# A change to a kernel

A Trainium2 kernel in Tile for eight cores. Each change is traced through the code before it is run; then its result is given, and at the end why.

## The inputs

From the reference program:

~~~python
D_MODEL = 1024
BATCH = 1
SEQ = 1024
DEPTH = 1
HEAD_DIM = 64
H_GROUP = D_MODEL // 128
W_GROUP = H_GROUP * HEAD_DIM
N_GROUPS = 3
D_MIX = N_GROUPS * W_GROUP
D_IN = N_GROUPS * 4 * W_GROUP + H_GROUP
CHUNK = 64
N_LEFT_CHUNKS = 8
BAND = (N_LEFT_CHUNKS + 1) * CHUNK
REL_CLIP = 128
Q_BLOCK = 128
EPS = 1e-6
kernel_name = "hymba_style_sb_chunk_fox_hybrid"
_drawn_inputs = setup_float32
def setup_float32(seed: int = 0) -> dict:
    key = jax.random.key(0)
    ks = jax.random.split(key, 10)
    f32 = jnp.float32
    x = jax.random.normal(ks[0], (BATCH, SEQ, D_MODEL), f32)
    norm_g = 1.0 + 0.02 * jax.random.normal(ks[1], (DEPTH, D_MODEL), f32)
    w_in = jax.random.normal(ks[2], (DEPTH, D_MODEL, D_IN), f32) * D_MODEL ** -0.5
    b_forget = 3.0 + 0.5 * jax.random.normal(ks[3], (DEPTH, H_GROUP), f32)
    q_norm_ch = 1.0 + 0.02 * jax.random.normal(ks[4], (DEPTH, HEAD_DIM), f32)
    k_norm_ch = 1.0 + 0.02 * jax.random.normal(ks[5], (DEPTH, HEAD_DIM), f32)
    q_norm_fox = 1.0 + 0.02 * jax.random.normal(ks[6], (DEPTH, HEAD_DIM), f32)
    k_norm_fox = 1.0 + 0.02 * jax.random.normal(ks[7], (DEPTH, HEAD_DIM), f32)
    rel_bias = 0.5 * jax.random.normal(ks[8], (DEPTH, H_GROUP, 2 * REL_CLIP + 1), f32)
    w_out = jax.random.normal(ks[9], (DEPTH, D_MIX, D_MODEL), f32) * D_MIX ** -0.5
    return {"x": x, "norm_g": norm_g, "w_in": w_in, "b_forget": b_forget,
            "q_norm_ch": q_norm_ch, "k_norm_ch": k_norm_ch,
            "q_norm_fox": q_norm_fox, "k_norm_fox": k_norm_fox,
            "rel_bias": rel_bias, "w_out": w_out}
def setup_float32(seed=0):
    import zlib
    import numpy as np
    out = dict(_drawn_inputs(seed))
    spreads = {}
    factors = {'norm_g': 6.671,
     'q_norm_ch': 8.0,
     'k_norm_ch': 8.0,
     'q_norm_fox': 8.0,
     'k_norm_fox': 8.0,
     'rel_bias': 3.834}
    for name, (base, spread) in spreads.items():
        noise = np.random.default_rng([zlib.crc32(name.encode()), seed]).standard_normal(out[name].shape)
        drawn = base * np.exp(spread * noise) if base else spread * noise
        out[name] = __import__('jax').numpy.asarray(drawn.astype(out[name].dtype))
    for name, factor in factors.items():
        out[name] = (out[name] * factor).astype(out[name].dtype)
    return out
def setup_inputs():
    return {k: jnp.asarray(v).astype(jnp.bfloat16) for k, v in setup_float32(0).items()}
~~~

## The kernel

This version passes the check below.

~~~python
import concourse.bass as bass
import concourse.tile as tile
from concourse import mybir
from concourse import replica_groups as rgs
BF = mybir.dt.bfloat16
FH = mybir.dt.float16
F32 = mybir.dt.float32
ALU = mybir.AluOpType
ACT = mybir.ActivationFunctionType
AX = mybir.AxisListType
NEG = -1.0e30
def input_shard_spec():
    return {}
def kernel(tc, ins, outs):
    nc = tc.nc
    x, w_in, w_out = ins["x"], ins["w_in"], ins["w_out"]
    out = outs[0]
    pid = nc.partition_id()
    S, D, NB = 1024, 1024, 8
    import contextlib
    with contextlib.ExitStack() as ctx:
        ctx.enter_context(nc.allow_non_contiguous_dma(reason="small strided parameter loads"))
        const = ctx.enter_context(tc.tile_pool(name="const", bufs=1))
        work = ctx.enter_context(tc.tile_pool(name="work", bufs=2))
        ps = ctx.enter_context(tc.tile_pool(name="ps", bufs=6, space=bass.MemoryType.PSUM))
        dram = ctx.enter_context(tc.tile_pool(name="dram", bufs=1, space=bass.MemoryType.DRAM))
        ET = mybir.EngineType
        MAN = {ET.Activation, ET.DVE, ET.PE, ET.Pool}
        ctx.enter_context(tc.manual_schedule(engines=MAN))
        def pst():
            return ps.tile([128, 512], F32, name="ps")
        def ptt(dt):
            return ps.tile([128, 1024], dt, name="pt", tag="pt", bufs=2)
        xall = const.tile([128, NB, D], BF, name="xall")
        xn = [xall[:, b, :] for b in range(NB)]
        wq = const.tile([128, 8, 129], BF, name="wq")
        wn = const.tile([128, 8, 256], BF, name="wn")
        wv = const.tile([128, 8, 384], BF, name="wv")
        def load_x(b, eng):
            eng.dma_start(out=xn[b], in_=x[0, b * 128:(b + 1) * 128, :])
        def load_w(dst, sec, n):
            col = pid * n + sec * 512
            nc.sync.dma_start(out=dst, in_=w_in[0, :, bass.ds(col, n)].rearrange("(k p) c -> p k c", p=128))
        gcol_b = const.tile([128, 8], BF, name="gcol_b")
        rb = const.tile([1, 257], BF, name="rb")
        load_x(0, nc.scalar)
        nc.scalar.dma_start(out=gcol_b[:], in_=ins["norm_g"][0, :].rearrange("(k p) -> p k", p=128))
        load_x(1, nc.scalar)
        load_x(2, nc.scalar)
        load_w(wq[:, :, 0:64], 0, 64)
        load_w(wq[:, :, 64:128], 1, 64)
        load_w(wq[:, :, 128:129], 12, 1)
        bfg_b = const.tile([128, 1], BF, name="bfg_b")
        nc.sync.dma_start(out=bfg_b[:], in_=ins["b_forget"][0:1, bass.ds(pid, 1)].to_broadcast([128, 1]))
        for b in range(3, 8):
            load_x(b, nc.sync)
        nc.sync.dma_start(out=rb[:], in_=ins["rel_bias"][0, bass.ds(pid, 1), :])
        for j, sec in enumerate((4, 5, 8, 9)):
            load_w(wn[:, :, 64 * j:64 * j + 64], sec, 64)
        gn_b = const.tile([128, 3], BF, name="gn_b")
        colv = lambda a: ins[a][0, :].rearrange("(p o) -> p o", o=1)
        nc.sync.dma_start(out=gn_b[0:64, 0:1], in_=colv("q_norm_ch"))
        nc.sync.dma_start(out=gn_b[64:128, 0:1], in_=colv("k_norm_ch"))
        nc.sync.dma_start(out=gn_b[0:64, 1:2], in_=colv("q_norm_fox"))
        nc.sync.dma_start(out=gn_b[0:64, 2:3], in_=colv("k_norm_fox"))
        for g in range(3):
            load_w(wv[:, :, 64 * g:64 * g + 64], 4 * g + 2, 64)
        for g in range(3):
            load_w(wv[:, :, 192 + 64 * g:192 + 64 * g + 64], 4 * g + 3, 64)
        def tri(name, dt, val_on, val_off, op, base, cm, step):
            t = const.tile([128, 128], dt, name=name)
            nc.gpsimd.memset(t[:], val_on)
            nc.gpsimd.affine_select(out=t[:], in_=t[:], pattern=[[step, 128]], compare_op=op,
                                    fill=val_off, base=base, channel_multiplier=cm)
            return t
        idb = tri("idb", BF, 1.0, 0.0, ALU.is_equal, 0, 1, -1)
        mhalf = const.tile([128, 4], F32, name="mhalf")
        nc.gpsimd.memset(mhalf[:], -0.5)
        warm = const.tile([128, 512], BF, name="warm")
        nc.vector.memset(warm[:], 0.0)
        idh = const.tile([128, 128], FH, name="idh")
        nc.vector.tensor_copy(idh[:], idb[:])
        gcol = const.tile([128, 8], F32, name="gcol")
        for _ in range(7):
            p = pst()
            nc.tensor.matmul(p[:], warm[:, 0:128], warm[:], start=True, stop=True)
        hT = const.tile([128, 8, S], BF, name="hT")
        ss = const.tile([128, 8], F32, name="ss")
        rr = const.tile([128, 8], F32, name="rr")
        rh = const.tile([128, 8], F32, name="rh")
        e64 = const.tile([128, 8], F32, name="e64")
        ms = const.tile([128, 8], F32, name="ms")
        def stats(b):
            sq = work.tile([128, D], BF, name="sqx")
            c = slice(b, b + 1)
            nc.scalar.activation(sq[:], xn[b], ACT.Square, accum_out=ss[:, c])
        def stats1(b):
            c = slice(b, b + 1)
            nc.gpsimd.tensor_scalar(ms[:, c], ss[:, c], 1.0 / D, 1e-6, op0=ALU.mult, op1=ALU.add)
            nc.gpsimd.tensor_tensor(rr[:, c], ms[:, c], mhalf[:, 0:1], op=ALU.pow)
        def stats2():
            nc.gpsimd.tensor_scalar(e64[:], ms[:], 64e-6, None, op0=ALU.mult)
            nc.gpsimd.tensor_scalar(rh[:], rr[:], 0.5, None, op0=ALU.mult)
        def xT(b):
            p = ptt(BF)
            for k in range(8):
                nc.tensor.transpose(p[:, k * 128:(k + 1) * 128], xn[b][:, k * 128:(k + 1) * 128], idb[:])
            nc.vector.tensor_copy(hT[:, :, b * 128:(b + 1) * 128], p[:].rearrange("p (k t) -> p k t", k=8))
        wqs = const.tile([128, 8, 129], FH, name="wqs")
        wns = const.tile([128, 8, 256], FH, name="wns")
        wvs = const.tile([128, 8, 384], FH, name="wvs")
        def scale_w(dst, src, ks=range(8), eng=None):
            for k in ks:
                if eng is None:
                    nc.vector.tensor_scalar(dst[:, k, :], src[:, k, :], gcol[:, k:k + 1], None, op0=ALU.mult)
                else:
                    eng.activation(dst[:, k, :], src[:, k, :], ACT.Copy, scale=gcol[:, k:k + 1])
        qk = {n: const.tile([66, S], FH, name=n) for n in ("qS", "kS", "qC", "kC", "qF", "kF")}
        qS, kS, qC, kC, qF, kF = (qk[n] for n in ("qS", "kS", "qC", "kC", "qF", "kF"))
        nS = const.tile([128, 8, 130], FH, name="nS")
        fl = const.tile([128, 8], F32, name="fl")
        bfg = const.tile([128, 1], F32, name="bfg")
        vv = const.tile([128, 8, 3, 64], BF, name="vv")
        sg = const.tile([128, 8, 192], F32, name="sg")
        def proj_sb(b):
            p = pst()
            for k in range(8):
                nc.tensor.matmul(p[:, 0:129], hT[:, k, b * 128:(b + 1) * 128], wqs[:, k, :],
                                 start=(k == 0), stop=(k == 7))
            nc.vector.tensor_scalar(nS[:, b, 0:129], p[:, 0:129], rr[:, b:b + 1], None, op0=ALU.mult)
        def sb_T(b):
            pt = pst()
            pv_ = pt[:].bitcast(FH) if hasattr(pt[:], "bitcast") else pt[:]
            for j in range(2):
                nc.tensor.transpose(pv_[:, j * 128:(j + 1) * 128], nS[:, b + j, 0:128], idh[:])
            cs = slice(b * 128, (b + 2) * 128)
            nc.vector.tensor_scalar(qS[0:64, cs], pv_[0:64, 0:256], -0.125, None, op0=ALU.mult)
            nc.scalar.activation(kS[0:64, cs], pv_[64:128, 0:256], ACT.Copy)
        pre = const.tile([128, 8], F32, name="fpre")
        zero8 = const.tile([128, 8], F32, name="zero8")
        def fox_scan():
            nc.scalar.activation(fl[:], nS[:, :, 128], ACT.Softplus, scale=-1.0, bias=bfg[:])
            nc.vector.memset(pre[:, 0:1], 0.0)
            nc.vector.tensor_tensor_scan(pre[:, 1:8], fl[:, 0:7], zero8[:, 0:7], 0.0, op0=ALU.add, op1=ALU.add)
        def fox_cum():
            p = pst()
            nc.tensor.matmul(p[:, 0:8], ucum[:], fl[:], start=True, stop=False)
            nc.tensor.matmul(p[:, 0:8], onesf[:], pre[:], start=False, stop=True)
            nc.vector.tensor_copy(nn[:, :, 256], p[:, 0:8])
            nc.vector.tensor_tensor(nn[:, :, 257], p[:, 0:8], nn[:, :, 256], op=ALU.subtract)
        st = {}
        nn = const.tile([128, 8, 258], FH, name="nn")
        def proj_norm(b):
            p = pst()
            for k in range(8):
                nc.tensor.matmul(p[:, 0:256], hT[:, k, b * 128:(b + 1) * 128], wns[:, k, :],
                                 start=(k == 0), stop=(k == 7))
            sq = work.tile([128, 256], F32, name="sqh")
            nc.scalar.activation(sq[:], p[:, 0:256], ACT.Square)
            st["q", b] = (p, sq)
        def norm_red(b):
            p, sq = st["q", b]
            r = work.tile([128, 8], F32, name="rsh", bufs=4)
            nc.vector.tensor_reduce(r[:, 0:4], sq[:].rearrange("p (g c) -> p g c", g=4), axis=AX.X, op=ALU.add)
            nc.gpsimd.tensor_scalar(r[:, 4:8], r[:, 0:4], e64[:, b:b + 1], None, op0=ALU.add)
            nc.gpsimd.tensor_tensor(r[:, 4:8], r[:, 4:8], mhalf[:], op=ALU.pow)
            st["n", b] = (p, r)
        def norm_mul(b):
            p, r = st["n", b]
            n = nn[:, b, :]
            nc.vector.tensor_tensor(n[:, 0:256].rearrange("p (g c) -> p g c", g=4),
                                    p[:, 0:256].rearrange("p (g c) -> p g c", g=4),
                                    r[:, 4:8].unsqueeze(2).to_broadcast([128, 4, 64]), op=ALU.mult)
        pN = {}
        def norm_T(b):
            n = nn[:, b, :]
            j = b % 2
            if j == 0:
                pN[b // 2] = (ptt(FH), ptt(FH))
            pc, pf = pN[b // 2]
            nc.tensor.transpose(pc[:, j * 128:(j + 1) * 128], n[:, 0:128], idh[:])
            nc.tensor.transpose(pf[0:64, j * 128:(j + 1) * 128], n[:, 128:192], idh[:])
            nc.tensor.transpose(pf[0:66, 256 + j * 128:256 + (j + 1) * 128], n[:, 192:258], idh[:])
        def norm_ev(b):
            pc, pf = pN[b // 2]
            cs = slice((b - 1) * 128, (b + 1) * 128)
            nc.scalar.activation(qC[0:64, cs], pc[0:64, 0:256], ACT.Copy, scale=gn[0:64, 0:1])
            nc.scalar.activation(kC[0:64, cs], pc[64:128, 0:256], ACT.Copy, scale=gn[64:128, 0:1])
            nc.vector.tensor_scalar(qF[0:64, cs], pf[0:64, 0:256], gn[0:64, 1:2], None, op0=ALU.mult)
            nc.vector.tensor_scalar(kF[:, cs], pf[0:66, 256:512], gn[0:66, 2:3], None, op0=ALU.mult)
        def proj_v(b):
            p = pst()
            for k in range(8):
                nc.tensor.matmul(p[:, 0:384], hT[:, k, b * 128:(b + 1) * 128], wvs[:, k, :],
                                 start=(k == 0), stop=(k == 7))
            nc.vector.tensor_scalar(vv[:, b, :, :].rearrange("p g c -> p (g c)"), p[:, 0:192], rr[:, b:b + 1], None,
                                    op0=ALU.mult)
            gr = work.tile([128, 192], F32, name="gr", bufs=3)
            nc.scalar.activation(gr[:], p[:, 192:384], ACT.Copy, scale=rh[:, b:b + 1])
            st["g", b] = gr
        def gate(b):
            gr = st["g", b]
            th = work.tile([128, 192], F32, name="th")
            nc.scalar.activation(th[:], gr[:], ACT.Tanh)
            nc.vector.scalar_tensor_tensor(sg[:, b, :], th[:], 1.0, gr[:], op0=ALU.add, op1=ALU.mult)
        def c0_of(hf, kb):
            return max(0, kb * 128 - hf * 512)
        nkb = lambda hf: 4 * hf + 4
        lp, wsb = {}, {}
        for hf in range(2):
            lp[hf] = const.tile([128, nkb(hf), 512], FH, name=f"lp{hf}")
            wsb[hf] = const.tile([128, nkb(hf), 512], BF, name=f"wsb{hf}")
        def sb_soft(hf, kb):
            c0 = c0_of(hf, kb)
            p = pst()
            q0 = hf * 512
            nc.tensor.matmul(p[:, c0:512], kS[:, kb * 128:(kb + 1) * 128], qS[:, q0 + c0:q0 + 512],
                             start=True, stop=True)
            nc.scalar.activation(lp[hf][:, kb, c0:512], p[:, c0:512], ACT.Softplus, scale=-1.0)
            if kb >= 4 * hf:
                d = lp[hf][:, kb, c0:c0 + 128]
                nc.gpsimd.affine_select(out=d, in_=d, pattern=[[1, 128]], compare_op=ALU.is_gt,
                                        fill=0.0, base=0, channel_multiplier=-1)
        sufs = {hf: const.tile([128, nkb(hf), 512], FH, name=f"suf{hf}") for hf in range(2)}
        def sb_suf(hf, kb):
            if kb == 0:
                return
            ns = sufs[hf]
            c0 = c0_of(hf, kb)
            if kb == nkb(hf) - 1:
                nc.vector.tensor_copy(ns[:, kb, c0:512], lp[hf][:, kb, c0:512])
            else:
                cp = c0_of(hf, kb + 1)
                nc.vector.tensor_tensor(ns[:, kb, cp:512], ns[:, kb + 1, cp:512], lp[hf][:, kb, cp:512], op=ALU.add)
                if cp > c0:
                    nc.vector.tensor_copy(ns[:, kb, c0:cp], lp[hf][:, kb, c0:cp])
        def sb_w(hf, kb):
            last = kb == nkb(hf) - 1
            c0 = c0_of(hf, kb)
            p = pst()
            q0 = hf * 512
            nc.tensor.matmul(p[:, c0:512], kS[:, kb * 128:(kb + 1) * 128], qS[:, q0 + c0:q0 + 512],
                             start=True, stop=False)
            if kb >= 4 * hf:
                nc.tensor.matmul(p[:, c0:c0 + 128], idb[:], mkq[:], start=False, stop=False)
            nc.tensor.matmul(p[:, c0:512], uinc[:], lp[hf][:, kb, c0:512], start=False, stop=last)
            if not last:
                cp = c0_of(hf, kb + 1)
                nc.tensor.matmul(p[:, cp:512], onesb[:], sufs[hf][:, kb + 1, cp:512], start=False, stop=True)
            nc.scalar.activation(wsb[hf][:, kb, c0:512], p[:, c0:512], ACT.Exp, scale=-1.0)
        def chunks_of(i, fox):
            if fox:
                return [list(range(c, min(c + 4, i + 1))) for c in range(0, i + 1, 4)]
            lo = max(0, i - 4)
            if i - lo == 4:
                return [[lo], list(range(lo + 1, i + 1))]
            return [list(range(lo, i + 1))]
        def att_z(i, fox):
            kt, qt = (kF, qF) if fox else (kC, qC)
            ch = chunks_of(i, fox)
            m = work.tile([128, 4], F32, name="mx", bufs=6)
            tiles = []
            for ci, bl in enumerate(ch):
                n = len(bl) * 128
                p = pst()
                adds = []
                for j, kb in enumerate(bl):
                    d = i - kb
                    cs = slice(j * 128, (j + 1) * 128)
                    if fox:
                        if d == 0:
                            adds.append((cs, idb[:], mc_qk[:]))
                    elif d == 1:
                        adds.append((slice(j * 128, (j + 2) * 128), idh[:], bb[:]))
                    elif d == 0 and j == 0:
                        adds.append((cs, idh[:], bb[:, 128:256]))
                    elif d == 4:
                        adds.append((cs, idb[:], mh4[:]))
                nc.tensor.matmul(p[:, 0:n], qt[:, i * 128:(i + 1) * 128], kt[:, bl[0] * 128:bl[0] * 128 + n],
                                 start=True, stop=not adds)
                for ai, (cs, l, r) in enumerate(adds):
                    nc.tensor.matmul(p[:, cs], l, r, start=False, stop=ai == len(adds) - 1)
                nc.vector.tensor_reduce(m[:, ci:ci + 1], p[:, 0:n], axis=AX.X, op=ALU.max, negate=True)
                tiles.append((p, n))
            if len(ch) == 2:
                nc.vector.tensor_tensor(m[:, 0:1], m[:, 0:1], m[:, 1:2], op=ALU.min)
            st[i, fox] = (m, tiles)
        den = const.tile([128, 8, 2], F32, name="den")
        def att_e(i, fox):
            m, tiles = st[i, fox]
            pr = work.tile([128, 1024], BF, name="pr", bufs=3)
            d = den[:, i, (1 if fox else 0):(2 if fox else 1)]
            o = 0
            for ci, (p, n) in enumerate(tiles):
                acc = d if ci == 0 else m[:, 2:3]
                nc.scalar.activation(pr[:, o:o + n], p[:, 0:n], ACT.Exp, bias=m[:, 0:1], accum_out=acc)
                o += n
            st["e", i, fox] = (pr, o, m, len(tiles))
        def att_t(i, fox):
            pr, o, m, nt = st["e", i, fox]
            d = den[:, i, (1 if fox else 0):(2 if fox else 1)]
            pt = ptt(BF)
            for j in range(o // 128):
                nc.tensor.transpose(pt[:, j * 128:(j + 1) * 128], pr[:, j * 128:(j + 1) * 128], idb[:])
            if nt == 2:
                nc.vector.tensor_tensor(d, d, m[:, 2:3], op=ALU.add)
            nc.vector.reciprocal(d, d)
            pT = work.tile([128, 1024], BF, name="pT", bufs=4)
            if fox:
                nc.vector.tensor_copy(pT[:, 0:o], pt[:, 0:o])
            else:
                nc.scalar.activation(pT[:, 0:o], pt[:, 0:o], ACT.Copy)
            st[i, fox] = pT
        PIECES = [[4, 5], [6, 7], [2, 3], [0, 1]]
        piece_of = {i: (pi, pc.index(i)) for pi, pc in enumerate(PIECES) for i in pc}
        mixed = [const.tile([128, len(pc), 192], BF, name=f"mixed{pi}") for pi, pc in enumerate(PIECES)]
        def pv(i):
            hf = i // 4
            late = i < 3
            if not late:
                for g in range(2):
                    gg = sg[:, i, 64 + 64 * g:128 + 64 * g]
                    nc.gpsimd.tensor_scalar(gg, gg, den[:, i, g:g + 1], None, op0=ALU.mult)
            cs = slice((i - 4 * hf) * 128, (i + 1 - 4 * hf) * 128)
            p = pst()
            for kb in range(i + 1):
                nc.tensor.matmul(p[:, 0:64], wsb[hf][:, kb, cs], vv[:, kb, 0, :], start=(kb == 0), stop=(kb == i))
            for fox in (False, True):
                pT = st[i, fox]
                lo = 0 if fox else max(0, i - 4)
                oc = slice(128, 192) if fox else slice(64, 128)
                for kb in range(lo, i + 1):
                    nc.tensor.matmul(p[:, oc], pT[:, (kb - lo) * 128:(kb - lo + 1) * 128],
                                     vv[:, kb, 2 if fox else 1, :], start=(kb == lo), stop=(kb == i))
            pi, j = piece_of[i]
            if late:
                nc.vector.tensor_tensor(mixed[pi][:, j, 0:64], p[:, 0:64], sg[:, i, 0:64], op=ALU.mult)
                for g in range(2):
                    c = slice(64 + 64 * g, 128 + 64 * g)
                    nc.vector.scalar_tensor_tensor(mixed[pi][:, j, c], p[:, c], den[:, i, g:g + 1], sg[:, i, c],
                                                   op0=ALU.mult, op1=ALU.mult)
            else:
                nc.vector.tensor_tensor(mixed[pi][:, j, :], p[:, 0:192], sg[:, i, :], op=ALU.mult)
        wo = const.tile([128, 12, D], BF, name="wo")
        ng = [8 // len(pc) for pc in PIECES]
        xr = [const.tile([128, 1024 // g], BF, name=f"xr{pi}") for pi, g in enumerate(ng)]
        recv = [const.tile([16 * len(pc), 8, 192], BF, name=f"recv{pi}") for pi, pc in enumerate(PIECES)]
        oall = [xall[:, pc[0]:pc[0] + len(pc), :].rearrange("p a n -> p (a n)").rearrange("p (r f) -> p r f", r=8)
                for pc in PIECES]
        RG = [list(range(8))]
        def late_loads():
            for g in range(3):
                for b2 in range(2):
                    i0 = 3 * b2 + g
                    t0, h = i0 // 2, i0 % 2
                    src = w_out[0, g * 512:(g + 1) * 512, :].rearrange("(a b c) n -> b c a n", b=2, c=64)
                    nc.sync.dma_start(out=wo[h * 64:h * 64 + 64, t0:t0 + 10:3, :], in_=src[b2])
            for pi, pc in enumerate(PIECES):
                w = 1024 // ng[pi]
                n = 16 * len(pc)
                for g in range(ng[pi]):
                    xs = x[0, pc[0] * 128:(pc[-1] + 1) * 128, g * w:(g + 1) * w].rearrange("(m r) f -> r m f", r=8)
                    nc.sync.dma_start(out=xr[pi][g * n:(g + 1) * n, :],
                                      in_=xs[bass.ds(pid, 1)].rearrange("o m f -> (o m) f"))
        cc_ = []
        def open_exchanges():
            cc_.append(ctx.enter_context(tc.collective(
                replica_groups=RG, shared_outs=[r[:] for r in recv] + [xall[:]], sems=2 * len(PIECES))))
        def exchange(pi):
            cc = cc_[0]
            s0 = cc.sems[pi]
            inc = cc.remote_dma_broadcast_einops(recv[pi][:], mixed[pi][:], remote_sem=s0,
                                                 rearrange="R (p S) b f -> S (b p) R f", sizes={"S": 8})
            cc.wait_inc(s0, inc, acquire=[recv[pi][:]])
        mTs = {}
        def out_T(pi):
            M = 16 * len(PIECES[pi])
            rv = recv[pi][:].rearrange("p r f -> p (r f)")
            mTs[pi] = []
            for h in range(2):
                p = ptt(BF)
                mT = const.tile([128, 6, M], BF, name=f"mT{pi}{h}")
                for t in range(6):
                    c = (6 * h + t) * 128
                    nc.tensor.transpose(p[:, t * M:(t + 1) * M], rv[:, c:c + 128], idb[0:M, 0:M])
                if h == 0:
                    nc.vector.tensor_copy(mT[:].rearrange("p t m -> p (t m)"), p[:, 0:6 * M])
                else:
                    nc.scalar.activation(mT[:].rearrange("p t m -> p (t m)"), p[:, 0:6 * M], ACT.Copy)
                mTs[pi].append(mT)
        def out_proj(pi):
            M = 16 * len(PIECES[pi])
            G, W = ng[pi], 1024 // ng[pi]
            ob = const.tile([128, W], BF, name=f"ob{pi}")
            pp = pst()
            for t in range(12):
                for n in range(G):
                    nc.tensor.matmul(pp[M * n:M * n + M, 0:W], mTs[pi][t // 6][:, t % 6, :], wo[:, t, n * W:(n + 1) * W],
                                     start=(t == 0), stop=(t == 11), tile_position=(0, M * n))
            nc.vector.tensor_tensor(ob[:], pp[:, 0:W], xr[pi][:], op=ALU.add)
            return ob
        def gather(pi, ob):
            cc = cc_[0]
            s1 = cc.sems[len(PIECES) + pi]
            for arm in tc.SwitchCoreId([ET.Pool], n=128):
                rank = arm.logical % 8
                base = arm.logical - rank
                phys = [rgs.logical_to_physical_core_id(base + r, arm.node_id_4) for r in range(8)]
                to = rgs.PhysicalAddress.from_phys(phys[0], node_id=arm.node_id_4)
                masks = [rgs.get_dma_mask_from_physical(p, phys[0]) for p in phys]
                cc.remote_dma(oall[pi][:, rank, :], ob[:], remote_sem=s1, pid=to.pnc, routing_id=to.rid,
                              dma_engine_mask=masks[rank])
                if rank == 0:
                    cc.wait_inc(s1, sum(bin(m).count("1") for m in masks), acquire=[oall[pi]])
            pc = PIECES[pi]
            W = 1024 // ng[pi]
            n = 16 * len(pc)
            for g in range(ng[pi]):
                eng = nc.sync if g % 2 == 0 or pi < len(PIECES) - 1 else nc.scalar
                eng.dma_start(out=out[0, pc[0] * 128:(pc[-1] + 1) * 128, g * W:(g + 1) * W]
                              .rearrange("(m r) f -> m r f", r=8),
                              in_=oall[pi][g * n:(g + 1) * n, :, :])
        def ctri(t, val_on, val_off, op, base, cm, step):
            nc.gpsimd.memset(t[:], val_on)
            nc.gpsimd.affine_select(out=t[:], in_=t[:], pattern=[[step, 128]], compare_op=op,
                                    fill=val_off, base=base, channel_multiplier=cm)
        uinc = const.tile([128, 128], FH, name="uinc")
        ucum = const.tile([128, 128], F32, name="ucum")
        onesf = const.tile([128, 128], F32, name="onesf")
        onesb = const.tile([128, 128], FH, name="onesb")
        flip = const.tile([128, 128], FH, name="flip")
        mkq = const.tile([128, 128], BF, name="mkq")
        mc_qk = const.tile([128, 128], BF, name="mc_qk")
        mh4 = const.tile([128, 128], BF, name="mh4")
        gn = const.tile([128, 3], F32, name="gn")
        rbc = const.tile([1, 1], F32, name="rbc")
        ext = const.tile([1, 512], FH, name="ext")
        extd = dram.tile([1, 512], FH, name="extd")
        tt = const.tile([128, 256], FH, name="tt")
        bb = const.tile([128, 256], FH, name="bb")
        nc.vector.memset(ext[:], 0.0)
        for n in ("qS", "kS", "qC", "kC"):
            nc.vector.memset(qk[n][64:66, :], 0.0)
        build = [
            lambda: ctri(uinc, 1.0, 0.0, ALU.is_ge, 0, 1, -1),
            lambda: ctri(ucum, 1.0 / 64, 0.0, ALU.is_ge, 0, -1, 1),
            lambda: (nc.gpsimd.memset(onesf[:], 1.0 / 64), nc.gpsimd.memset(onesb[:], 1.0)),
            lambda: nc.gpsimd.memset(qF[64:66, :], 64.0),
            lambda: nc.gpsimd.memset(gn[64:66, 1:3], 1.0),
            lambda: ctri(flip, 1.0, 0.0, ALU.is_equal, -127, 1, 1),
            lambda: ctri(mkq, 0.0, -NEG, ALU.is_gt, 0, -1, 1),
            lambda: ctri(mc_qk, 0.0, NEG, ALU.is_ge, 0, 1, -1),
            lambda: (nc.gpsimd.memset(mh4[:], 0.0), nc.gpsimd.memset(mh4[64:128, 0:64], NEG)),
        ]
        def load_bias():
            nc.vector.tensor_copy(rbc[:], rb[:, 256:257])
            nc.vector.tensor_scalar(ext[:, 0:257], rb[:], rbc[:], None, op0=ALU.subtract)
            nc.sync.dma_start(out=extd[:], in_=ext[:])
            e0 = extd[0:1, 1:2]
            nc.sync.dma_start(out=tt[:], in_=bass.AP(tensor=e0.tensor, offset=e0.offset, ap=[[1, 128], [1, 256]]))
        def build_bb():
            p = pst()
            nc.tensor.matmul(p[:, 0:128], tt[:, 128:256], flip[:], start=True, stop=True)
            nc.tensor.matmul(p[:, 128:256], tt[:, 0:128], flip[:], start=True, stop=True)
            nc.vector.tensor_copy(bb[:], p[:, 0:256])
            nc.vector.memset(bb[0:64, 192:256], -60000.0)
        def gains():
            nc.vector.tensor_copy(gn[0:64, 0:2], gn_b[0:64, 0:2])
            nc.vector.tensor_scalar(gn[64:128, 0:1], gn_b[64:128, 0:1], 8.0, None, op0=ALU.mult)
            nc.vector.tensor_scalar(gn[0:64, 2:3], gn_b[0:64, 2:3], 8.0, None, op0=ALU.mult)
        soft0 = [(0, kb) for kb in range(3, -1, -1)]
        soft1 = [(1, kb) for kb in range(7, -1, -1)]
        scr = const.tile([1, 2], F32, name="scr")
        for b in range(4):
            stats(b)
        for b in range(8):
            xT(b)
            stats1(b)
            build[b]()
            if b == 7:
                build[8]()
            if b + 4 < 8:
                stats(b + 4)
            if b == 2:
                nc.vector.tensor_copy(gcol[:], gcol_b[:])
                scale_w(wqs, wq)
                nc.vector.tensor_scalar(bfg[:], bfg_b[:], -1.0, None, op0=ALU.mult)
                for _ in range(6):
                    p = pst()
                    nc.tensor.matmul(p[:], warm[:, 0:128], warm[:], start=True, stop=True)
            if b == 3:
                nc.scalar.activation(scr[:, 0:1], bfg[0:1, :], ACT.Softplus)
            if b >= 3:
                proj_sb(b - 3)
            if b in (5, 7):
                sb_T(b - 5)
        stats2()
        proj_sb(5)
        proj_sb(6)
        proj_sb(7)
        scale_w(wns, wn, range(5))
        scale_w(wns, wn, range(5, 8), nc.scalar)
        sb_soft(*soft0[0])
        sb_soft(*soft0[1])
        sb_T(4)
        proj_norm(0)
        sb_T(6)
        norm_red(0)
        load_bias()
        late_loads()
        nc.vector.memset(zero8[:], 0.0)
        gains()
        fox_scan()
        proj_norm(1)
        sb_soft(*soft0[2])
        sb_soft(*soft0[3])
        fox_cum()
        pend = []
        todo = list(soft1)
        for u in range(2, 9):
            if u >= 3:
                norm_mul(u - 3)
            norm_red(u - 1)
            for h in pend:
                sb_suf(*h)
            if u == 6:
                build_bb()
            if u >= 5:
                scale_w(wvs, wv, range(2 * u - 10, 2 * u - 8))
            if u < 8:
                proj_norm(u)
            if u >= 3:
                norm_T(u - 3)
                if u % 2 == 0:
                    norm_ev(u - 3)
            now = [todo.pop(0) for _ in range(0 if u == 8 else 2 if u in (5, 7) else 1)]
            for h in now:
                sb_soft(*h)
            pend = now
            if u == 8:
                nc.scalar.activation(scr[:, 1:2], scr[:, 0:1], ACT.Exp)
        norm_mul(6)
        norm_mul(7)
        def NT():
            norm_T(6)
            norm_T(7)
            norm_ev(7)
        units = [(i, fox) for i in (4, 5, 6, 7, 3, 2, 1, 0) for fox in (False, True)]
        V = lambda b: (lambda: proj_v(b))
        W = lambda hf, kb: (lambda: sb_w(hf, kb))
        G = lambda b: (lambda: gate(b))
        P = lambda i: (lambda: pv(i))
        X = lambda pi: (lambda: exchange(pi))
        def OM(pi):
            return lambda: gather(pi, out_proj(pi))
        OT = lambda pi: (lambda: out_T(pi))
        U = lambda: [sb_suf(*h) for h in soft0]
        fill = {
            0: [NT, W(1, 7), W(1, 6), W(1, 5), W(1, 4)],
            1: [W(1, 3), W(1, 2), V(1)],
            2: [G(0), G(1), W(1, 1), W(1, 0), V(2), V(4)],
            3: [G(2), G(4), V(3)],
            4: [G(3), P(4), V(5), U],
            5: [G(5), V(6)],
            6: [P(5), X(0), G(6), V(7)],
            7: [P(6), G(7), W(0, 3), W(0, 2)],
            8: [W(0, 1), W(0, 0), OT(0)],
            9: [P(7), X(1), OM(0)],
            10: [],
            11: [P(3)],
            12: [],
            13: [P(2), X(2), OT(1)],
            14: [OM(1)],
            15: [P(1)],
        }
        open_exchanges()
        proj_v(0)
        att_z(*units[0])
        for u, un in enumerate(units):
            att_e(*un)
            if u == 0:
                for f in fill[u]:
                    f()
            if u + 1 < len(units):
                att_z(*units[u + 1])
            if u > 0:
                for f in fill[u]:
                    f()
            att_t(*un)
        pv(0)
        exchange(3)
        out_T(2)
        OM(2)()
        out_T(3)
        OM(3)()
~~~

## The check

Each version is built for the chip and then run in the instruction-level simulator with its race detector on. The run must end, and the outputs must be finite and agree with the reference within bounds. A version can fail by a data race, a semaphore race, a deadlock, NaN or inf, wrong values, a read of memory that it has not written, or a refusal by the build. The simulator fills memory that was never written with NaN and refuses most reads of bytes that still belong to an earlier tile. Tile gives a tile its slot at its first write; tiles of one tag take their slots in the order in which the code first writes them, while other ready work may be reordered; a deadlock over slots is found when the kernel is built.

## Change 1, to the kernel above

~~~diff
--- before.py
+++ after.py
@@ -195,7 +195,7 @@
                                  start=(k == 0), stop=(k == 7))
             nc.vector.tensor_scalar(vv[:, b, :, :].rearrange("p g c -> p (g c)"), p[:, 0:192], rr[:, b:b + 1], None,
                                     op0=ALU.mult)
-            gr = work.tile([128, 192], F32, name="gr", bufs=3)
+            gr = work.tile([128, 192], F32, name="gr", bufs=4)
             nc.scalar.activation(gr[:], p[:, 192:384], ACT.Copy, scale=rh[:, b:b + 1])
             st["g", b] = gr
         def gate(b):
@@ -388,17 +388,22 @@
                 else:
                     nc.scalar.activation(mT[:].rearrange("p t m -> p (t m)"), p[:, 0:6 * M], ACT.Copy)
                 mTs[pi].append(mT)
-        def out_proj(pi):
+        pps = {}
+        def out_proj(pi, t0, t1):
             M = 16 * len(PIECES[pi])
             G, W = ng[pi], 1024 // ng[pi]
-            ob = const.tile([128, W], BF, name=f"ob{pi}")
-            pp = pst()
-            for t in range(12):
+            if t0 == 0:
+                pps[pi] = pst()
+            pp = pps[pi]
+            for t in range(t0, t1):
                 for n in range(G):
                     nc.tensor.matmul(pp[M * n:M * n + M, 0:W], mTs[pi][t // 6][:, t % 6, :], wo[:, t, n * W:(n + 1) * W],
                                      start=(t == 0), stop=(t == 11), tile_position=(0, M * n))
+            if t1 < 12:
+                return
+            ob = const.tile([128, W], BF, name=f"ob{pi}")
             nc.vector.tensor_tensor(ob[:], pp[:, 0:W], xr[pi][:], op=ALU.add)
-            return ob
+            gather(pi, ob)
         def gather(pi, ob):
             cc = cc_[0]
             s1 = cc.sems[len(PIECES) + pi]
@@ -551,45 +556,53 @@
         G = lambda b: (lambda: gate(b))
         P = lambda i: (lambda: pv(i))
         X = lambda pi: (lambda: exchange(pi))
-        def OM(pi):
-            return lambda: gather(pi, out_proj(pi))
+        C = lambda pi, t0, t1: (lambda: out_proj(pi, t0, t1))
         OT = lambda pi: (lambda: out_T(pi))
         U = lambda: [sb_suf(*h) for h in soft0]
         fill = {
             0: [NT, W(1, 7), W(1, 6), W(1, 5), W(1, 4)],
             1: [W(1, 3), W(1, 2), V(1)],
-            2: [G(0), G(1), W(1, 1), W(1, 0), V(2), V(4)],
-            3: [G(2), G(4), V(3)],
-            4: [G(3), P(4), V(5), U],
-            5: [G(5), V(6)],
-            6: [P(5), X(0), G(6), V(7)],
-            7: [P(6), G(7), W(0, 3), W(0, 2)],
+            2: [V(2), V(4), G(0), G(1), W(1, 1), W(1, 0)],
+            3: [V(3), G(2), G(4)],
+            4: [V(5), P(4), G(3), U],
+            5: [V(6), G(5)],
+            6: [P(5), X(0), V(7), G(6)],
+            7: [P(6), W(0, 3), W(0, 2), G(7)],
             8: [W(0, 1), W(0, 0), OT(0)],
-            9: [P(7), X(1), OM(0)],
-            10: [],
-            11: [P(3)],
-            12: [],
-            13: [P(2), X(2), OT(1)],
-            14: [OM(1)],
-            15: [P(1)],
+            9: [P(7), X(1)],
+            10: [C(0, 0, 6)],
+            11: [P(3), C(0, 6, 9)],
+            12: [C(0, 9, 12), OT(1)],
+            13: [P(2), X(2), C(1, 0, 3)],
+            14: [C(1, 3, 6)],
+            15: [P(1), C(1, 6, 9)],
         }
         open_exchanges()
         proj_v(0)
         att_z(*units[0])
-        for u, un in enumerate(units):
-            att_e(*un)
+        nz, ne = 1, 0
+        for u in range(len(units)):
+            if ne <= u:
+                att_e(*units[u])
+                ne = u + 1
             if u == 0:
                 for f in fill[u]:
                     f()
-            if u + 1 < len(units):
-                att_z(*units[u + 1])
+            ahead = u + 2 if u < 8 else u + 3
+            while nz < min(ahead, len(units)):
+                att_z(*units[nz])
+                nz += 1
             if u > 0:
                 for f in fill[u]:
                     f()
-            att_t(*un)
+            if u >= 5 and ne < len(units):
+                att_e(*units[ne])
+                ne += 1
+            att_t(*units[u])
+        out_proj(1, 9, 12)
         pv(0)
         exchange(3)
         out_T(2)
-        OM(2)()
+        out_proj(2, 0, 12)
         out_T(3)
-        OM(3)()
+        out_proj(3, 0, 12)
~~~

### Trace

1. Hunks in order.
- `gr` goes from `bufs=3` to `bufs=4` (pool `work`, SBUF).
- `out_proj` takes `t0, t1`, holds its `ps` tile in `pps[pi]` across calls, and calls `gather` itself when `t1` is 12.
- `OM` becomes `C`. In `fill`, the `V` entries move before the `G` entries, and piece 0 and 1 projections are split over units 10 to 15. `OT(1)` moves from 13 to 12.
- The unit loop gets counters `nz` and `ne`. `att_z` runs further ahead from u=8, and `att_e` runs one ahead from u=5. Tags touched: `ps` (6), `pt` (2), `mx` (6), `pr` (3), `pT` (4).
- The tail runs `out_proj(1, 9, 12)`, then pieces 2 and 3 whole.

2. Space for `gr`. One more slot is 192 × 4 = 768 B per partition. A rough sum of the const tiles gives about 176 KB (with `wo` 24576, `xall` 16384, `hT` 16384), and the work pool adds about 25 KB. That is about 201 KB against about 208 KiB usable, so the growth fits.

3. Is `gr` deep enough for the new order? PE, ACT, DVE and Pool follow code order, since `manual_schedule(engines=MAN)` names them. The activation that writes `gr` and the Tanh that reads it are both on ACT, so a `gr` slot must be released by code that comes earlier. `proj_v(0)` and V(1) leave {0,1}. In fill 2, V(2) and V(4) make {0,1,2,4}, exactly four. G(0) and G(1) then leave {2,4}. In fill 3, V(3) is the fifth allocation and comes after G(0); three are live, and G(2), G(4) leave {3}. In fill 4, V(5) gives {3,5} and G(3) leaves {5}. Fills 5, 6 and 7 never exceed two. With three slots V(4) would have waited on G(0) behind it; the line `bufs=4` removes that.

4. Do the moved gates still precede their readers? pv(4) in fill 4 reads `sg[:, 4, :]`, written by G(4) in fill 3. pv(5) in fill 6 follows G(5) in fill 5. pv(6) in fill 7 follows G(6), and pv(7) in fill 9 follows G(7). G(0) to G(3) finish by fill 4, long before P(3). For `vv`, P(4) needs blocks 0 to 4 and V(3) is in fill 3; P(5) needs V(5) from fill 4; P(6) needs V(6) from fill 5; P(7) needs V(7) from fill 6. All writers come first.

5. The loop by hand.
- u=0: e0, fill 0, z1, t0.
- u=4: e4, z5, fill 4, t4.
- u=5: `ne` is 5, so e5; z6; fill 5; e6; t5.
- u=6: `ne` is 7, so no e at the top; z7; fill 6; e7; t6.
- u=7: z8, fill, e8, t7.
- u=8: `ahead` is 11: z9, z10, fill, e9, t8.
- u=13: z15, fill, e14, t13.
- u=14: no z, fill, e15, t14.
- u=15: `ne` is 16, so fill, t15.

Every e(u) follows its z(u), and every t(u) its e(u). All sixteen units run exactly once.

6. Can the `ps` ring deadlock now that scores and `pps` stay open? Units 0 to 7 (i ≥ 4) use two tiles each, units 8 to 15 one. At u=5, z6 holds 2 and V(6) makes 3. At u=8, z9 and z10 make 2, and each W brings 3. At u=10, z11, z12 and `pps[0]` make 3; e11 leaves 2. At u=11, z13 makes 3 and P(3) makes 4. At u=12, z13, z14 and `pps[0]` make 3 until the `tensor_tensor` into `ob`. At u=13, z14, z15, P(2) or `pps[1]` make 3. The maximum is 4 of 6. Under strict rotation, `pps[0]` is followed by only z13, P(3), z14 before its release, and `pps[1]` by only P(1). No reuse reaches an open tile.

7. Other tags. `pt`: each `att_t` takes one tile and evacuates it; `out_T` takes two, both evacuated inside the call. `pr`: from u=5, e(u+1) precedes t(u), so 2 of 3 are live. `mx`: `m` lives from z to t (t reads `m[:, 2:3]` only with two tiles), at most about three units, below 6. `pT`: t0 to t3 fill four slots, and P(4) in fill 4 frees two before t4. After t5 four are live, and P(5) frees two before t6. P(6) does so before t7, and later counts are lower. This closes.

8. Split accumulation in one bank. `start=(t == 0)` occurs only in the first slice, per quadrant, because M is 32 and the outputs start at partitions 0, 32, 64, 96. The Trainium skill's PSUM page says a `first_mm` clears bits for the bank and written quadrants only. Would another matmul between slices clear these? Scores, pv and transposes write other live tiles, and each tile pads to its own bank. The slices 0–6, 6–9, 9–12 and 0–3, 3–6, 6–9, 9–12 cover t = 0..11 once each. `ob` reads `pp` only in the last slice, and `if t1 < 12: return` keeps it so. No DVE or ACT access meets the bank mid-group.

9. Operands of the slices. C(0,0,6) at u=10 reads `mTs[0]`, made by OT(0) in fill 8 after X(0) in fill 6. OT(1) in fill 12 follows X(1) in fill 9, and C(1,0,3) is in fill 13. `mixed[0]` is complete at P(5), `mixed[1]` at P(7), `mixed[2]` at P(2), just before X(2). P(3) at u=11 needs t8, t9 and `wsb[0]`, whose W entries run in fills 7 and 8 after `U` in fill 4. P(2) needs t10 and t11, P(1) needs t12 and t13; both are in place.

10. Remote order and semaphores. Code order before: X0, X1, gather 0, X2, gather 1, X3, gather 2, gather 3. Now gather 0 comes at u=12 before X2 at 13, and gather 1 before `exchange(3)`: the same order. Each still uses its own `cc.sems` entry, with increments unchanged. `oall` overlays `xall`, whose block reads end in the `xT` loop, and `xall` is in `shared_outs` before either version's gathers. The collective's internal code is not printed; nothing it receives has changed.

11. Names: `OM` has no remaining caller, `gather` is bound before `out_proj` is first called, and `ob{pi}` is created once per piece.

12. Weighing. No fault was found. The riskiest new access is the `ps` bank kept open across units by `pps[pi]`; the count of at most 4 live tiles against `bufs=6` closes it. The next is `gr`, closed by `bufs=4` at exactly four live. The forecast is that the version passes.

Verdict before the run: it passes the check (chance of passing: 92 in 100).

### Result

The version passed the check.

## Why change 1 passed

A near version deadlocked:

~~~text
concourse.bass_interp.DeadlockException: Deadlock detected!
Tile gr_933 (needed by I-934, InstActivation from kernel.py::199) is waiting for a slot of tag 'gr' (without tag= or offset=, a tile's tag is its name) of pool 'work' (bufs=3); all of that tag's slots are held by gr_785, gr_887, gr_921.
Tile ps_969 (needed by I-970, InstMatmult from kernel.py::279) is waiting for a slot of tag 'ps' (without tag= or offset=, a tile's tag is its name) of pool 'ps' (bufs=6); all of that tag's slots are held by ps_903, ps_906, ps_923, ps_941, ps_946, ps_965.
If the tiles on a line above must be live at the same time, raise bufs= for their tag or give some of them another tag.
[cut]
~~~

From that version to this one:

~~~diff
--- before.py
+++ after.py
@@ -196,5 +196,5 @@
             nc.vector.tensor_scalar(vv[:, b, :, :].rearrange("p g c -> p (g c)"), p[:, 0:192], rr[:, b:b + 1], None,
                                     op0=ALU.mult)
-            gr = work.tile([128, 192], F32, name="gr", bufs=3)
+            gr = work.tile([128, 192], F32, name="gr", bufs=4)
             nc.scalar.activation(gr[:], p[:, 192:384], ACT.Copy, scale=rh[:, b:b + 1])
             st["g", b] = gr
~~~

The order could most easily have broken at the `gr` ring. Fill 2 now reads `[V(2), V(4), G(0), G(1), W(1, 1), W(1, 0)]`, so `proj_v` runs for blocks 2 and 4 before either `gate` has read block 0 or 1. With blocks 0 and 1 already allocated, four `gr` tiles are live at once. `bufs=4` in `gr = work.tile([128, 192], F32, name="gr", bufs=4)` covers exactly that.

The two versions differ only there. With three slots the message has gr_933, needed by the activation I-934, waiting while gr_785, gr_887 and gr_921 hold the tag; by code order these are blocks 0, 1 and 2, and gr_933 is block 4. The gate that would free block 0 stands behind that activation on the ACT queue, which `manual_schedule(engines=MAN)` keeps in code order. The `ps` line is likely a consequence: ACT is stuck, so score and `sb_w` banks are not read out.

Before the change, `G(0), G(1)` stood ahead of `V(2), V(4)`, which kept three slots enough. After it, `G(0)` and `G(1)` leave {2, 4}, V(3) makes three, and later fills hold at most two. The rule, when all of a tag's slots are held the writer that needs one must not depend for the release of every one of them on code that stands behind it on an engine kept in code order, comes from the message and the code.

On a chip. No chip run of this version is shown, and a pass in the simulator leaves that open.

The trace in hindsight. The forecast was right. Step 3 decided it: it listed {0,1,2,4}, and its remark that "With three slots V(4) would have waited on G(0) behind it" is what the near version's message shows.

The `ps` peak of 4 holds at u=11 (z12, z13, `pps[0]`, P(3)), and `pT` peaks at four.

Step 12 ranked the `ps` bank above `gr`, though `gr` has no spare slot and `ps` has two. Step 10 left the collective's unprinted internals open; the pass settles the exchange order for the simulator only.

To carry over. When producers are moved ahead of the consumers that free their tiles, under engines kept in code order, count the live tiles of that tag at each allocation and compare the peak with `bufs`.
